# A change to a kernel

A Trainium2 kernel in raw Bass. Each change is traced through the code before it is run; then its result is given, and at the end why.

## The inputs

From the reference program:

~~~python
D_MODEL = 1024
BATCH = 1
SEQ = 512
DEPTH = 2
N_MIXERS = 2
SSM_GROUP = 16
SSM_GROUPS = D_MODEL // SSM_GROUP
SSM_STATE = 64
CONV_WIDTH = 3
FFN_HIDDEN = ((8 * D_MODEL + 3 * 256 - 1) // (3 * 256)) * 256
N_SSM_LAYERS = (DEPTH + 1) // 2
N_CONV_LAYERS = DEPTH // 2
RMS_EPS = 1e-6
DT_MIN = 1e-3
DT_MAX = 1e-1
N_ATTN_LAYERS = (DEPTH + 1) // 2
N_HGRN_LAYERS = DEPTH // 2
ATTN_HEAD_DIM = 64
ATTN_HEADS = D_MODEL // ATTN_HEAD_DIM
DILATED_PATTERNS = ((128, 1), (512, 4), (2048, 16))
N_GROUPS = len(DILATED_PATTERNS)
ROPE_THETA = 10000.0
HGRN_EXPAND = 128
HGRN_HEADS = D_MODEL // HGRN_EXPAND
HGRN_DK = HGRN_EXPAND
HGRN_DV = D_MODEL // HGRN_HEADS
HGRN_CHUNK = 64
D_FF = 4 * D_MODEL
LN_EPS = 1e-5
DEEPNORM_ALPHA = (2 * DEPTH) ** 0.25
DEEPNORM_BETA = (8 * DEPTH) ** -0.25
F32 = jnp.float32
_drawn_inputs = setup_inputs
def setup_inputs(seed=0):
    out = dict(first_inputs(seed))
    for name, value in second_inputs(seed + 1).items():
        if name != "x":
            out[name + "_2"] = value
    return out
def setup_inputs(seed=0):
    import zlib
    import numpy as np
    out = dict(_drawn_inputs(seed))
    spreads = {}
    factors = {'norm1_g': 4.498,
     'norm2_g': 6.319,
     'b_ada': 2.91,
     'ssm_a_re': 64.0,
     'ssm_a_im': 47.384,
     'ssm_log_step': 55.64,
     'ssm_b_re': 64.0,
     'ssm_b_im': 64.0,
     'ssm_c_re': 64.0,
     'ssm_c_im': 64.0,
     'final_g': 2.819,
     'hgrn_norm_g_2': 24.077,
     'lb_logits_2': 8.0}
    for name, (base, spread) in spreads.items():
        noise = np.random.default_rng([zlib.crc32(name.encode()), seed]).standard_normal(out[name].shape)
        drawn = base * np.exp(spread * noise) if base else spread * noise
        out[name] = __import__('jax').numpy.asarray(drawn.astype(out[name].dtype))
    for name, factor in factors.items():
        out[name] = (out[name] * factor).astype(out[name].dtype)
    return out
~~~

## The kernel

This version passes the check below. Parts that the changes do not touch are left out, as marked.

~~~python
import itertools
import math
from contextlib import ExitStack
import numpy as np
from concourse import mybir
from concourse.alu_op_type import AluOpType as ALU
F32 = mybir.dt.float32
F32R = mybir.dt.float32r
BF16 = mybir.dt.bfloat16
I32 = mybir.dt.int32
ACT = mybir.ActivationFunctionType
AX = mybir.AxisListType
P = 128
D = 1024
T = 512
# ... lines 16 to 20 left out
CL = 8
NC_S5 = T // CL
# ... lines 23 to 49 left out
HB = ((6, 0), (6, 0), (6, 4), (6, 4))
# ... lines 51 to 61 left out
    before = 0 if n == 1 else 10 + 12 * (n - 2)
# ... lines 63 to 67 left out
    before = 0 if n == 1 else 7 + 9 * (n - 2)
# ... lines 69 to 85 left out
def build(nc, xT, xU, cT, cC, adap, adaw, bada, norms, s5a, s5bc, s5d, wstream, convw, lnp, hgn, lbl,
          rot, masks, hmask, consts, jsel, gsel, out):
    with ExitStack() as ctx:
# ... lines 89 to 93 left out
        X = sb("X", [P, KT, T])
        cst = sb("cst", [P, 3 * P + 4])
        ident, ones_d, ones_h = cst[:, 0:P], cst[:, P:2 * P], cst[:, 2 * P:3 * P]
        MODS = sb("MODS", [P, 96])
# ... lines 98 to 112 left out
        PS = ctx.enter_context(nc.psum_tensor("PS", [P, 8, 512], F32))
# ... lines 114 to 116 left out
        etmp = sb("etmp", [P, 2, 8, 4, 16], c=s5)
# ... lines 118 to 122 left out
        S5A = sb("S5A", [P, 3, 32], c=s5)
        BM = sb("BM", [P, 2, 64], c=s5)
        prmi = sb("prmi", [P, 32], I32, c=s5)
        XU = sb("XU", [P, 64, NC_S5], c=s5)
        BC = sb("BC", [P, 4, 32, 16], c=s5)
        RHO = sb("RHO", [P, 32, NC_S5], c=s5)
        CS = sb("CS", [P, 2, 32, NC_S5], c=s5)
# ... lines 130 to 139 left out
        prm = sb("prm", [P, 24, 32], c=s5)
        AP_ = sb("AP_", [P, 2, 9, 32], c=s5)
        QP = sb("QP", [P, 2, 8, 32], c=s5)
# ... lines 143 to 146 left out
        U_s = sb("U_s", [P, 2, 8, NC_S5], c=s5)
        rt = sb("rt", [P, 2, 4 * NC_S5], c=s5)
        Xin = sb("Xin", [P, 2, 4, NC_S5 + 1], c=s5)
# ... lines 150 to 173 left out
        QKT = ([QKb[x // 2][:, x % 2, :] for x in range(6)], [QK[:, x, :] for x in range(6)])
# ... lines 175 to 198 left out
        SS = sb("SS", [P, 7, P], c=hg)
# ... lines 200 to 211 left out
        xu_in, xu2_in = sem("xu_in"), sem("xu2_in")
# ... lines 213 to 218 left out
        acc_ready = sem("acc_ready")
        free_act = sem("free_act")
        free_dve = sem("free_dve")
        out_done = sem("out_done")
        v_ord = sem("v_ord")
        a_ord = sem("a_ord")
        nm_x = sem("nm_x")
        nm_sq = sem("nm_sq")
        nm_sa = sem("nm_sa")
        nm_mm = sem("nm_mm")
        nm_xs = sem("nm_xs")
        nm_mean = sem("nm_mean")
        nm_v = sem("nm_v")
        nm_r0 = sem("nm_r0")
        nm_t = sem("nm_t")
        nm_h = sem("nm_h")
        nm_l = sem("nm_l")
        nm_xb = sem("nm_xb")
        acc_half = sem("acc_half")
        class Order:
            def __init__(self, eng, s):
                self.eng, self.s, self.n = eng, s, 0
            def step(self, ins):
                ins.then_inc(self.s, 1)
                self.n += 1
            def sync(self):
                self.eng.wait_ge(self.s, self.n)
            def link(self, ins):
                self.step(ins)
# ... lines 248 to 254 stand in the diff
        hid_h = sem("hid_h")
        hid_l = sem("hid_l")
        at_s = {n: sem("at_" + n) for n in (
            "swap",
            "qf",
            "swf",
            "qk",
            "v0t",
            "v0x",
            "v0",
            "v",
            "s",
            "max",
            "p",
            "pn",
            "pt",
            "ptc",
            "o",
            "otl")}
        def by_block(a, f):
            return a[:, 256 * f:256 * f + 256].rearrange("p (b r n) -> p r b n", b=4, r=2)
        def by_class2(a, f):
            return a[:, 256 * f:256 * f + 256].rearrange("p (r b n) -> p r b n", r=2, b=4)
        def w_part(w, wa, p, h, n):
            if P_ATTN <= p < P_ATTNO:
                return wa[p % 2][:, h * n:(h + 1) * n]
            return w[:, p % 2, h * HALF:h * HALF + n]
        def w_high(p, h, n):
            return w_part(Wh, WhA, p, h, n)
        def w_low(p, h, n):
# ... lines 285 to 287 left out
        hg_s = {n: sem("hg_" + n) for n in (
# ... lines 289 to 313 left out
            "gh",
            "gl")}
# ... lines 316 to 318 left out
        def qcoef(t, c):
            return QP[:, c, :, 4 * t:4 * t + 4].rearrange("p j (i o) -> p i j o", o=1).broadcast_to([P, 4, 8, 16])
        QPP = PS[:, 0, 0:384].rearrange("p (c j i) -> p c j i", c=2, j=8)
        def qcoef_ps(t, c):
            return QPP[:, c, :, 4 * t - 8:4 * t - 4].rearrange("p j (i o) -> p i j o", o=1).broadcast_to([P, 4, 8, 16])
        def bmat(t, c):
            return BC[:, c, 4 * t:4 * t + 4, :].rearrange("p i (o h) -> p i o h", o=1).broadcast_to([P, 4, 8, 16])
# ... lines 326 to 333 left out
        def _(sp):
            sp.dma_start(S5A[:, :, :], s5a).then_inc(s5a_in, 16)
# ... lines 336 to 349 left out
            sp.dma_start(XU[:, 0:16, :], xU[:, 0:16, :]).then_inc(xu_in, 16)
# ... lines 351 to 394 left out
        def _(pe):
# ... lines 396 to 412 left out
            for k in range(N_ADA_PE):
                if k == N_ADA_PE - 2:
# ... lines 415 to 417 left out
                    for j in range(CL):
                        last = mm(PS[:, 5, 0:NC_S5], JS[:, j, :], rr[:, j, :], start=j == 0, stop=j == CL - 1)
# ... lines 420 to 429 left out
            pe.wait_ge(s5_s["row"], 1)
            for j in range(4):
                last = mm(PS[:, 4, 4 * j:4 * j + 4], arow[:, j * P:(j + 1) * P], ident.rearrange("p (a x) -> p a x", a=4)[:, :, 0], start=True, stop=True)
            last.then_inc(s5_s["col"], 1)
            def s5_transposes(t, c):
                pe.wait_ge(s5_s[("f", "f1")[c]], t + 1)
# ... lines 436 to 440 left out
            def s5_lags(t):
                b = t % 2
                pe.wait_ge(s5_s["bb"], t + 1)
# ... lines 444 to 458 left out
            def s5_increments(t):
# ... lines 460 to 462 left out
                if t:
                    pe.wait_ge(s5_s["xin"], t)
# ... lines 465 to 476 left out
            for t in range(KT):
# ... lines 478 to 483 left out
                pe.wait_ge(s5_s["xin"], t + 1)
                if t:
                    pe.wait_ge(s5_s["yi"], t)
                for i in range(4):
                    for c in range(2):
                        for e in range(2):
                            r = slice(64 * e, 64 * e + 64)
                            last = mm(PS[r, 5, i * P:(i + 1) * P], Xin[r, c, i, 0:NC_S5], Et[r, b, c, :, i, :], start=c == 0, stop=c == 1)
                last.then_inc(s5_s["inter"], 1)
# ... lines 493 to 495 left out
                pe.wait_ge(s5_s["us"], t + 1)
                if t:
                    pe.wait_ge(s5_s["gl"], t)
# ... lines 499 to 505 left out
                pe.wait_ge(s5_s["yi"], t + 1)
# ... lines 507 to 568 left out
            def swiglu(p0, n, name):
                h0 = HID[name]
                p, done = p0, 0
# ... lines 572 to 585 left out
            def sq_relu(p0, n, name):
                h0 = HID[name]
                for ci in range(4):
                    for j in range(4):
                        p = p0 + 4 * ci + j
# ... lines 591 to 616 left out
            for j in range(3):
                product(P_SSM + j, j % 2, KT, 4, Gh, Gl, by_k=j == 0,
                        ready=(lambda k: pe.wait_ge(s5_s["gl"], k + 1)) if j == 0 else None)
# ... lines 620 to 643 left out
            def attn_k(p, m, bank, k):
                c0 = k * 384 + m * P
                o = PS[:, bank, :]
# ... lines 647 to 717 left out
            def outputs(un, r):
# ... lines 719 to 724 left out
                def one(h, v, j, lo, hi, start=False, stop=False):
                    return mm(PS[64 * h:64 * h + 64, 6, r * P + lo:r * P + hi], v[:, 64 * h:64 * h + 64], PT[h][:, j * P + lo:j * P + hi],
# ... lines 727 to 730 left out
                for w, (lo, hi) in ((0, (0, 64)), (2, (64, 96)), (1, (96, P))):
                    for hf in range(2):
                        for h in range(2):
                            last = one(h, V0[:, 2 * w + hf, :], hf, lo, hi, stop=hf == 1)
# ... lines 735 to 787 left out
            def hg_tile(part, m, bank, ks, inc=0):
                p, w, c = part
                s = p % 2
                for k in ks:
                    c0 = (k // 4) * HALF + (k % 4) * w + c + m * P
                    o = PS[:, bank, :]
# ... lines 794 to 798 left out
            def hg_values(part, r, bank, inc=0):
                p, w, c = part
                s = p % 2
                tk = slice(r * P, (r + 1) * P)
                o = PS[:, bank + r // 2, (r % 2) * 256:(r % 2) * 256 + 256]
# ... lines 804 to 912 left out
            def out_fill(i):
                if i == 0:
                    pe.wait_ge(split_l, 2 * P_HGRNO + 2)
                    pe.wait_ge(hg_s["sf"], 4 * 4)
                    pe.wait_ge(hg_s["gl"], 6)
# ... lines 918 to 925 left out
            for k in (6, 7):
                pe.wait_ge(hg_s["gl"], k + 1)
# ... lines 928 to 935 left out
        def _(act):
# ... lines 937 to 1007 left out
            A(csb[:, :, :], cs[:, :].rearrange("p (k o) -> p k o", o=1).broadcast_to([P, KT, 32]), ACT.Silu).then_inc(s5_s["cact"], 1)
# ... lines 1009 to 1011 left out
            act.wait_ge(s5_s["prm_v"], 1)
            A(PS[:, 0, 0:224], PH[:, :, :].rearrange("p k i -> p (k i)"), ACT.Sin).then_inc(s5_s["prm_a"], 1)
            A(SH[:, :, :], PH[:, :, :], ACT.Sin, scale=0.5).then_inc(s5_s["prm_a"], 1)
# ... lines 1015 to 1022 left out
            act.wait_ge(s5_s["prm_v"], 2)
            nc.scalar.copy(RHO[:, :, 1:], prm[:, 12, :].rearrange("p (i o) -> p i o", o=1).broadcast_to([P, 32, NC_S5 - 1])).then_inc(rho_done, 1)
            act.wait_ge(s5_s["rn"], 1)
            nc.scalar.copy(PS[:, 2, :], Rn[:, :]).then_inc(s5_s["rnp"], 1)
            act.wait_ge(ada_pe, N_ADA_PE)
            nc.scalar.copy(arow[:, :], PS[:, 3, :]).then_inc(s5_s["row"], 1)
            def s5_ft(t):
# ... lines 1030 to 1036 left out
                nc.scalar.copy(Bb[:, t % 2].rearrange("p c (i h) -> p c i h", i=4), Ft[:, t % 2, :, :, 0, :]).then_inc(s5_s["bb"], 1)
            def s5_u(t):
                act.wait_ge(s5_s["xr"], t + 1)
                A(u_s[:, t % 2, :], u_s[:, t % 2, :], ACT.Identity, bias=AB_f[:, 1, t:t + 1]).then_inc(s5_s["us"], 1)
            def s5_uu(t):
                if t == 0:
                    act.wait_ge(s5_s["abu"], 1)
                act.wait_ge(s5_s["xu"], t + 1)
                for g in range(8):
                    last = A(U_s[:, t % 2, g, :], U_s[:, t % 2, g, :], ACT.Identity, scale=AB_U[:, g, t:t + 1], bias=AB_U[:, g, 8 + t:9 + t])
                last.then_inc(s5_s["u"], 1)
            s5_ft(0)
            s5_uu(0)
            s5_u(0)
            s5_uu(1)
            for t in range(KT):
                if t + 1 < KT:
                    s5_ft(t + 1)
                act.wait_ge(s5_s["inter"], t + 1)
                if t:
                    act.wait_ge(s5_s["y"], t)
                nc.scalar.copy(Yi[:, :, :, :].rearrange("p j g h -> p g j h"),
                               PS[:, 5, :].rearrange("p (g j h) -> p g j h", g=4, j=8)).then_inc(s5_s["yi"], 1)
                if t + 1 < KT:
                    s5_u(t + 1)
                if t + 2 < KT:
                    s5_uu(t + 2)
                act.wait_ge(s5_s["y"], t + 1)
                o.link(A(PS[:, 7, :], PS[:, 7, :], ACT.Gelu_apprx_tanh))
                nc.scalar.copy(Gh[:, t, :], PS[:, 7, :]).then_inc(s5_s["gh"], 1)
                if t == KT - 2:
                    split(0, half_width(0))
            act.wait_ge(s5_s["gl"], KT)
            for j in range(4):
# ... lines 1071 to 1086 left out
                if j < 3:
                    act.wait_ge(hid_t, 2 * j + 2)
                    act.sem_inc(free_act, 1)
# ... lines 1090 to 1105 left out
            act.sem_inc(free_act, 1)
# ... lines 1107 to 1112 left out
            def act_free(n_hid_t):
                act.wait_ge(hid_t, n_hid_t)
                act.sem_inc(free_act, 1)
# ... lines 1116 to 1130 left out
            def down_pair(p):
                ahead(p)
                act.sem_inc(free_act, 1)
            def swiglu(p0):
                p = p0
# ... lines 1136 to 1164 left out
            def attn_swap(un, i):
# ... lines 1166 to 1169 left out
                for a in range(4):
                    ins = nc.scalar.copy(swp[i % 2][32 * a:32 * a + 32, :], PS[32 * (a ^ 1):32 * (a ^ 1) + 32, attn_bank(un, i), :])
                ins.then_inc(at_s["swap"], 1)
# ... lines 1173 to 1194 left out
            def attn_v0(un):
                for i, lo, hi in ((9, 0, 4), (10, 4, 6)):
                    act.wait_ge(at_s["v0x"], 2 * un + i - 8)
                    nc.scalar.copy(V0[:, lo:hi, :].rearrange("p j e -> p (j e)"), PS[:, attn_bank(un, i), 0:(hi - lo) * P]).then_inc(at_s["v0"], 1)
            for un in range(8):
                p = P_ATTN + 3 * un
                for i in range(9):
                    if i == 0:
                        if un:
                            attn_v12(un - 1, 8)
                            attn_v0(un - 1)
                            act.sem_inc(free_act, 3)
# ... lines 1207 to 1221 left out
            act.sem_inc(free_act, 2)
# ... lines 1223 to 1229 left out
            act.sem_inc(free_act, 1)
            act.sem_inc(free_act, 1)
            down_pair(P_ATTNO + 1)
            norm(5, lambda k: LNP[:, 1, k:k + 1])
            def sq_relu(p0):
                for ci in range(4):
                    for j in range(4):
                        p = p0 + 4 * ci + j
# ... lines 1238 to 1243 left out
            def hg_gates(un):
                fp, qp, vp = (x[0] for x in hgrn_parts(un))
                if un:
                    act.wait_ge(hg_s["gl"], 2 * un)
# ... lines 1248 to 1274 left out
            def hg_copy_values(un):
                pv = hgrn_parts(un)[2][0]
                bank = 4 if un else 6
# ... lines 1278 to 1280 left out
                nc.scalar.copy(HV[:, :, :], PS[:, bank:bank + 2, :].rearrange("p b (r e) -> p (b r) e", r=2)).then_inc(hg_s["v"], 1)
            def hg_core(un, p2, p3):
# ... lines 1283 to 1298 left out
                for h in range(2):
# ... lines 1300 to 1304 left out
                    nc.scalar.copy(Gh[:, g, :], Hon[:, :]).then_inc(hg_s["gh"], 1)
# ... lines 1306 to 1313 left out
            act.sem_inc(free_act, P_HGRNO - P_HGRN)
            hg_core(3, P_HGRNO + 1, None)
            act.sem_inc(free_act, 1)
# ... lines 1317 to 1321 left out
        def _(dve):
            o = Order(dve, v_ord)
            V_ = nc.vector
            TT, TS, STT = V_.tensor_tensor, V_.tensor_scalar, V_.scalar_tensor_tensor
            link, step, sync = o.link, o.step, o.sync
            def low(p, widths):
                s = p % 2
                for h in range(2):
                    dve.wait_ge(split_h, 2 * p + h + 1)
                    w = w_high(p, h, widths[h]).bitcast(F32)
                    TT(w_low(p, h, widths[h]), raw[:, h, 0:widths[h]], w, ALU.subtract).then_inc(split_l, 1)
            def low_half(p, h):
                dve.wait_ge(split_h, 2 * p + h + 1)
                w = half_width(p)[h]
                TT(w_low(p, h, w), raw[:, h, 0:w], w_high(p, h, w).bitcast(F32), ALU.subtract).then_inc(split_l, 1)
# ... lines 1337 to 1344 left out
            pr = [prm[:, i, :] for i in range(24)]
            MAGIC = 12582912.0
            n, r, q, m, s = pr[12], pr[13], pr[14], pr[15], pr[7]
            lr, dt, li = pr[0], pr[1], S5A[:, 1, :]
            step(TS(lr, S5A[:, 0, :], -1e-4, None, ALU.min))
            step(TS(m, S5A[:, 2, :], -87.3, None, ALU.is_ge))
            link(TS(r, S5A[:, 2, :], -87.0, 88.0, ALU.max, ALU.min))
            step(TT(pr[17], lr, lr, ALU.mult))
            link(TS(q, r, 1.0 / math.log(2.0), MAGIC, ALU.mult, ALU.add))
            step(TT(pr[16], li, li, ALU.mult))
            link(TS(n, q, -MAGIC, None, ALU.add))
            step(TT(pr[17], pr[17], pr[16], ALU.add))
            link(STT(r, n, -0.693359375, r, ALU.mult, ALU.add))
            step(V_.reciprocal(pr[17], pr[17]))
            link(STT(r, n, 2.12194440e-4, r, ALU.mult, ALU.add))
            step(TS(prmi[:, :], n, 127.0, 8388608.0, ALU.add, ALU.mult))
            link(TS(q, r, 1.0 / 5040, 1.0 / 720, ALU.mult, ALU.add))
# ... lines 1362 to 1368 left out
            x, ang, trn = pr[2], pr[6], pr[5]
            turns, angles = prm[:, 18:24, :], PH[:, 1:7, :]
            step(TT(x, lr, dt, ALU.mult))
            link(TT(pr[4], li, dt, ALU.mult))
            step(TS(m, x, -87.3, None, ALU.is_ge))
            step(TS(r, x, -87.0, 88.0, ALU.max, ALU.min))
            link(TS(trn, pr[4], 1.0 / (2 * math.pi), MAGIC, ALU.mult, ALU.add))
            step(TS(q, r, 1.0 / math.log(2.0), MAGIC, ALU.mult, ALU.add))
            link(TS(trn, trn, -MAGIC, None, ALU.add))
            step(TS(n, q, -MAGIC, None, ALU.add))
            link(STT(ang, trn, -c1, pr[4], ALU.mult, ALU.add))
# ... lines 1380 to 1383 left out
            step(TS(prmi[:, :], n, 127.0, 8388608.0, ALU.add, ALU.mult))
            step(TS(q, r, 1.0 / 5040, 1.0 / 720, ALU.mult, ALU.add))
            for k in range(1, 7):
                step(TS(PH[:, k, :], ang, float(2 ** (k + 2)), None, ALU.mult))
            step(TS(PH[:, 0, :], ang, 3.1415925, -3.1415925, ALU.min, ALU.max))
            sync()
            step(TT(s, m, prmi[:, :].bitcast(F32), ALU.mult))
            step(TT(q, q, r, ALU.mult))
            link(TS(turns, angles, 1.0 / (2 * math.pi), MAGIC, ALU.mult, ALU.add))
            step(STT(q, q, 1.0 / 120, r, ALU.add, ALU.mult))
            link(TS(turns, turns, -MAGIC, None, ALU.add))
            step(STT(q, q, 1.0 / 24, r, ALU.add, ALU.mult))
            link(STT(angles, turns, -c1, angles, ALU.mult, ALU.add))
            step(STT(q, q, 1.0 / 6, r, ALU.add, ALU.mult))
            link(STT(angles, turns, -c2h, angles, ALU.mult, ALU.add))
            step(STT(q, q, 0.5, r, ALU.add, ALU.mult))
            link(STT(angles, turns, -(c2 - c2h), angles, ALU.mult, ALU.add))
            TS(angles, angles, 3.1415925, -3.1415925, ALU.min, ALU.max).then_inc(s5_s["prm_v"], 1)
            link(STT(q, q, 1.0, r, ALU.add, ALU.mult))
            link(STT(pr[3], q, 1.0, s, ALU.add, ALU.mult))
            link(TT(pr[12], pr[3], pr[3], ALU.mult))
            link(TT(pr[12], pr[12], pr[12], ALU.mult))
            TT(pr[12], pr[12], pr[12], ALU.mult).then_inc(s5_s["prm_v"], 1)
            step(V_.memset(RHO[:, :, 0:1], 0.0))
            step(V_.memset(CS[:, 0, :, 0:1], 1.0))
            step(V_.memset(Xin[:, :, :, 0:1], 0.0))
            link(V_.memset(CS[:, 1, :, 0:1], 0.0))
            dve.wait_ge(s5_s["prm_a"], 2)
            rot_s = PS[:, 0, 0:448].rearrange("p (x k i) -> p x k i", x=2, k=7)
            sin, cos = rot_s[:, 0, 0, :], rot_s[:, 1, 0, :]
            link(TT(SH[:, :, :], SH[:, :, :], SH[:, :, :], ALU.mult))
            link(TS(rot_s[:, 1], SH[:, :, :], -2.0, 1.0, ALU.mult, ALU.add))
            ar, ai = AP_[:, 0, :, :], AP_[:, 1, :, :]
            step(V_.memset(ar[:, 0, :], 1.0))
# ... lines 1418 to 1456 stand in the diff
                    return a.rearrange("p (o i) c -> p o i c", o=1).broadcast_to([P, 2, w, n])
                y = rot_s[:, :, k + 1, lo:hi].rearrange("p x (i o) -> p x i o", o=1).broadcast_to([P, 2, w, n])
                p0 = PS[:, 6:8, :].rearrange("p b n -> p (b n)")[:, 0:2 * w * n].rearrange("p (x i c) -> p x i c", x=2, i=w)
                p1 = ct[:, 0:2 * w * n].rearrange("p (x i c) -> p x i c", x=2, i=w)
                step(TT(p0, both(CS[:, 0, lo:hi, 0:n]), y, ALU.mult))
# ... lines 1462 to 1471 stand in the diff
            dve.wait_ge(s5_s["rn"], 1)
            def s5_u(t):
                if t >= 2:
                    dve.wait_ge(s5_s["fir"], t - 1)
                STT(u_s[:, t % 2, :], X[:, t, :], AB_f[:, 0, t:t + 1], PS[:, 2, :], ALU.mult, ALU.mult).then_inc(s5_s["xr"], 1)
            def s5_uu(t):
                if t >= 2:
                    dve.wait_ge(s5_s["inc"], t - 1)
                if t == 2:
                    dve.wait_ge(xu2_in, 16)
                TT(U_s[:, t % 2], XU[:, 8 * t:8 * t + 8, :], PS[:, 0, 448:].rearrange("p (o c) -> p o c", o=1).broadcast_to([P, 8, NC_S5]),
                   ALU.mult).then_inc(s5_s["xu"], 1)
            def s5_kf(t):
                dve.wait_ge(s5_s["kx"], t + 1)
                if t:
                    dve.wait_ge(s5_s["fir"], t)
                link(TT(Kf[:, :, :], PS[:, 3, :].rearrange("p (l n) -> p l n", l=8), BM[:, 0:1, :].broadcast_to([P, 8, 64]), ALU.mult))
                STT(Kf[:, 0, :], BM[:, 1, :], S5D[:, t:t + 1], Kf[:, 0, :], ALU.mult, ALU.add).then_inc(s5_s["kf"], 1)
            def s5_f1(t):
                b = t % 2
                p0 = PS[:, 6, :].rearrange("p (i j h) -> p i j h", i=4, j=8)
                p1 = rt[:, :, :].rearrange("p x n -> p (x n)").rearrange("p (i j h) -> p i j h", i=4, j=8)
                coef = qcoef_ps if t >= 2 else qcoef
                step(TT(p0, coef(t, 0), bmat(t, 1), ALU.mult))
                link(TT(p1, coef(t, 1), bmat(t, 0), ALU.mult))
                if t >= 2:
                    dve.wait_ge(s5_s["tr"], 2 * t - 2)
                    dve.wait_ge(s5_s["bb"], t - 1)
                TT(Ft[:, b, 1], p0, p1, ALU.add).then_inc(s5_s["f1"], 1)
                dve.wait_ge(s5_s["f1"], t + 1)
            fl = "p i c -> p (i c)"
            def s5_states(t):
                def twice(a):
                    return a.rearrange("p (o n) -> p o n", o=1).broadcast_to([P, 2, 4 * NC_S5])
                co, si = (twice(CS[:, x, 4 * t:4 * t + 4, :].rearrange(fl)) for x in range(2))
                rho = RHO[:, 4 * t:4 * t + 4, :].rearrange(fl)
                S, Q = (PS[:, bank, :].rearrange("p (x n) -> p x n", x=2) for bank in (4, 6))
                dve.wait_ge(s5_s["inc"], t + 1)
                step(TT(Q, S, co, ALU.mult))
                step(TT(rt[:, :, :], S, si, ALU.mult))
                sync()
                step(TT(Q[:, 0], Q[:, 0], rt[:, 1], ALU.add))
                step(TT(Q[:, 1], Q[:, 1], rt[:, 0], ALU.subtract))
                sync()
                for c in range(2):
                    step(V_.tensor_tensor_scan(S[:, c], rho, Q[:, c], 0.0, ALU.mult, ALU.add))
                sync()
                step(TT(Q, S, co, ALU.mult))
                step(TT(rt[:, :, :], S, si, ALU.mult))
                sync()
                if t:
                    dve.wait_ge(s5_s["inter"], t)
                q, r2 = ([a[:, x].rearrange("p (i c) -> p i c", i=4) for x in range(2)] for a in (Q, rt))
                step(TT(Xin[:, 0, :, 1:], q[0], r2[1], ALU.subtract))
                step(TT(Xin[:, 1, :, 1:], q[1], r2[0], ALU.add))
                sync()
                dve.sem_inc(s5_s["xin"], 1)
            def s5_low(t):
# ... lines 1530 to 1540 stand in the diff
            step(TT(PS[:, 4, 40:48].rearrange("p (a j) -> p j a", a=2), sums[:, :, 0:2], bias[:, :, 0:2], ALU.add))
            link(TT(PS[:, 4, 24:32].rearrange("p (a j) -> p j a", a=2), sums[:, :, 2:4], bias[:, :, 2:4], ALU.add))
            link(STT(PS[:, 4, 32:40], PS[:, 4, 24:32], 1.0, NRM[:, 0, :], ALU.add, ALU.mult))
# ... lines 1544 to 1551 stand in the diff
            dve.wait_ge(s5_s["rnp"], 1)
            dve.wait_ge(x_in, 16)
            s5_u(0)
            double(5, 16, 32)
            link(V_.tensor_copy(QPP[:, :, :, :], QP[:, :, :, 8:32]))
# ... lines 1557 to 1563 stand in the diff
                if t:
                    s5_low(t - 1)
                if t == KT - 1:
                    s5_kf(t)
                    low(0, half_width(0))
                if t + 1 < KT:
                    s5_u(t + 1)
                if t + 2 < KT:
                    s5_uu(t + 2)
                if t + 2 < KT:
                    s5_f1(t + 2)
                if t + 1 < KT:
                    s5_states(t + 1)
            s5_low(KT - 1)
            def ada2(a):
                dve.wait_ge(ada2_in[a % 2], 16 * (a // 2 + 1))
                for m in range(2):
                    w = adab[:, a % 2, m * D:(m + 1) * D]
                    x = 2 * ADA2[a] + m
                    ins = STT(w, w, 1.0, c_act2[:, :], ALU.mult, ALU.mult, accum_out=MODS[:, x:x + 1])
                    if m:
                        ins.then_inc(ada2_used, 1)
                    else:
                        step(ins)
            def add_square(n, k, h=0):
                f = first_halved(n)
                c = slice(0, T) if k < f else half(h)
                dve.wait_ge(nm_sq, squares_done(n, k, h))
                if k > 1:
                    dve.wait_ge(nm_sa, square_adds_done(n, k - 1, h))
                TT(SQA[:, c], SQA[:, c], sq[:, k % 2, c], ALU.add).then_inc(nm_sa, 1)
            for j in range(4):
# ... lines 1596 to 1604 left out
                if j == 3:
                    link(TT(MODS[:, 24:40], MODS[:, 24:40], bada2[:, 8:24], ALU.add))
                    link(STT(AM[:, 1, :], MODS[:, 32:40], 1.0, NRM[:, 1, :], ALU.add, ALU.mult))
                    dve.sem_inc(s5_s["mods"], 1)
# ... lines 1609 to 1622 left out
                dve.sem_inc(free_dve, 1)
# ... lines 1624 to 1639 left out
            def rstd(n, h):
                gain, bias, eps = NORM[n]
                ln, b, c = LN_INDEX.get(n), norm_bank(n, h), half(h)
                if ln is not None:
                    dve.wait_ge(nm_mean, 2 * ln + h + 1)
                    link(V_.tensor_copy(mu[:, c], PS[:, b + 1, c]))
# ... lines 1646 to 1648 left out
                    for k in range(AHEAD):
                        step(TT(tmp[:, k % 4, c], X[:, k, c], mu[:, c], ALU.subtract))
                else:
                    dve.wait_ge(nm_mm, 8 + halves_done(n, h))
                    TS(nv[:, 2, c], PS[:, b, c], eps, None, ALU.add).then_inc(nm_v, 1)
                dve.wait_ge(nm_r0, 1 + halves_done(n, h))
                newton(Rn[:, c], nv[:, 2, c], nv[:, 0, c], nv[:, 1, c])
            def scaled(n, k, h):
# ... lines 1657 to 1659 left out
                if n in LN_INDEX:
                    if k >= AHEAD:
                        if n == 8 and k >= 4:
                            dve.wait_ge(nm_l, normed_done(8, k - 4, h))
                        link(TT(t, X[:, k, c], mu[:, c], ALU.subtract))
# ... lines 1665 to 1669 left out
            def lowp(n, k, h):
# ... lines 1671 to 1676 left out
                if bias is None:
                    TT(class_half(Hl[:, k, :], h), X[:, k, c].rearrange("p (n r) -> p n r", r=4), class_half(hh, h), ALU.subtract).then_inc(nm_l, 1)
                else:
                    STT(Hl[:, k, c], tmp[:, k % 4, c], bias(k), hh[:, c], ALU.add, ALU.subtract).then_inc(nm_l, 1)
# ... lines 1681 to 1697 left out
            dve.sem_inc(free_dve, 1)
# ... lines 1699 to 1701 left out
            def last_down(p, n, add):
                ln = LN_INDEX.get(n)
                def tiles(k, h):
# ... lines 1705 to 1716 left out
                    if ln is not None:
                        for x in (k, k + 1) if k == 4 else (k,):
                            dve.wait_ge(nm_x, tiles_done(n, x, h))
                            sync()
                            ins = TT(nv[:, 0, c], nv[:, 0, c], X[:, x, c], ALU.add)
                            if x < KT - 2:
                                step(ins)
                            else:
                                ins.then_inc(nm_xs, 1)
# ... lines 1726 to 1739 left out
                dve.sem_inc(free_dve, 1)
# ... lines 1741 to 1749 left out
            def hidden_out(t, g):
                dve.wait_ge(hid_h, t + 1)
                TT(Gl[:, g, :], tmp[:, t % 4, :], Gh[:, g, :].bitcast(F32), ALU.subtract).then_inc(hid_l, 1)
            def up_swiglu(p, g0):
# ... lines 1754 to 1760 left out
                dve.sem_inc(free_dve, 1)
# ... lines 1762 to 1765 left out
            def down(p, m0, add, final=None, ln=False, fetch=True):
                if fetch:
                    ahead(p)
                for m in range(4):
                    dve.wait_ge(acc_ready, 4 * p + m + 1)
                    ins = add(m0 + m, PS[:, 4 * (p % 2) + m, :], slice(0, T))
                    if final is None:
                        step(ins)
                        continue
                    ins.then_inc(nm_x, 1)
# ... lines 1776 to 1784 left out
                dve.sem_inc(free_dve, 1)
            def gated(g2):
                return lambda k, ps, c: STT(X[:, k, c], ps, MODS[:, g2 + k:g2 + k + 1], X[:, k, c], ALU.mult, ALU.add)
            def swiglu(p0, g2, n):
                p = p0
                for tiles in DFF_CHUNKS0:
# ... lines 1791 to 1799 left out
                    for d in range(2):
                        if tiles == DFF_CHUNKS0[2] and d == 1:
                            if n == 2:
# ... lines 1803 to 1806 left out
                                dve.sem_inc(s5_s["mods"], 1)
# ... lines 1808 to 1837 left out
            def sq_relu(p0, n):
                for ci in range(4):
                    for j in range(2):
                        p = p0 + 4 * ci + j
# ... lines 1842 to 1846 left out
                        dve.sem_inc(free_dve, 1)
# ... lines 1848 to 1851 left out
                    for d in range(2):
                        if ci == 3 and d == 1:
                            last_down(p0 + 4 * ci + 3, n, deepnorm2(False))
                        else:
                            down(p0 + 4 * ci + 2 + d, 4 * d, deepnorm(ci == 0, 16 * (LN_INDEX[n])), n if ci == 3 else None, True)
            swiglu(P_FFN_A, 40, 2)
            dve.wait_ge(late_in, 16 * 4)
            TT(LB[:, 2, :], LB[:, 1, :], LB[:, 0, :], ALU.subtract).then_inc(lb_diff, 1)
            link(V_.memset(CVb[:, 0:2], 0.0))
            for j in range(8):
# ... lines 1862 to 1868 left out
                link(TS(tmp[:, 3, :], CVb[:, 2:], CW[:, 2, j:j + 1], None, ALU.mult))
# ... lines 1870 to 1873 left out
                dve.sem_inc(free_dve, 1)
                dve.wait_ge(hid_h, t + 1)
                TT(Gl[:, j, :], tmp[:, 3, :], Gh[:, j, :].bitcast(F32), ALU.subtract).then_inc(hid_l, 1)
# ... lines 1877 to 1882 left out
            def attn_rot(un, i):
# ... lines 1884 to 1891 left out
                if i == 1:
                    for f in range(2):
                        ins = TT(by_block(QKT[un % 2][1], f), by_class2(tmp[:, 0, :], f), by_class2(tmp[:, 1, :], f), ALU.add)
                        if f == 0:
                            step(ins)
                    ins.then_inc(at_s["qk"], 1)
# ... lines 1898 to 1901 left out
            def attn_max(un, r):
                dve.wait_ge(at_s["s"], 4 * un + r + 1)
                for h in range(2):
                    j = 2 * (r % 2) + h
                    V_.tensor_tensor_reduce(Pr[h][:, :], PS[:, 4 + h, :], MK[:, r, :], -0.125, 3.0e38, ALU.add, ALU.min, sm[:, 0, j:j + 1]).then_inc(at_s["max"], 1)
            def attn_weights(un, r):
                for h in range(2):
                    j = 2 * (r % 2) + h
                    dve.wait_ge(at_s["p"], 8 * un + 2 * r + h + 1)
                    link(V_.reciprocal(sm[:, 1, j:j + 1], sm[:, 1, j:j + 1]))
                    TS(Pr[h][:, :], Pr[h][:, :], sm[:, 1, j:j + 1], None, ALU.mult).then_inc(at_s["pn"], 1)
            def attn_out(un):
                dve.wait_ge(at_s["o"], 4 * un + 4)
                src = PS[:, 6, :].rearrange("p (r n) -> p r n", r=4)
                hi = Gh[:, un, :].rearrange("p (n r) -> p r n", r=4)
                link(V_.tensor_copy(hi, src))
                TT(Gl[:, un, :].rearrange("p (n r) -> p r n", r=4), src, hi.bitcast(F32), ALU.subtract).then_inc(at_s["otl"], 1)
            for un in range(8):
# ... lines 1920 to 1931 left out
                dve.sem_inc(free_dve, 3 if un < 7 else 2)
# ... lines 1933 to 1939 left out
            dve.sem_inc(free_dve, 1)
# ... lines 1941 to 1945 left out
            def hg_gates(un):
                for h in range(2):
# ... lines 1948 to 1950 left out
                    TS(Hf[h][:, :], Hf[h][:, :], oml, lb, ALU.mult, ALU.add).then_inc(hg_s["f"], 1)
                    dve.wait_ge(hg_s["sf"], 4 * un + 2 * h + 2)
                    TS(Hkd[h][:, :], Hemb[h][:, :], oml, None, ALU.mult).then_inc(hg_s["k1"], 1)
                if 0 < un < 3:
                    low_next(P_HGRN + 3 * un + 2)
                for h in range(2):
                    g = 2 * un + h
                    dve.wait_ge(hg_s["ln"], g + 1)
                    V_.tensor_tensor_scan(Hb[h][:, :], RST[:, :], Hf[h][:, :], 0.0, ALU.mult, ALU.add).then_inc(hg_s["b"], 1)
                    dve.wait_ge(hg_s["b"], g + 1)
                    bb = Hb[h][:, :].rearrange("p (c i) -> p c i", i=64)
                    TT(Hf[h][:, :].rearrange("p (c i) -> p c i", i=64), bb[:, :, 63:64].broadcast_to([P, 8, 64]), bb, ALU.subtract).then_inc(hg_s["bd"], 1)
# ... lines 1963 to 1980 left out
            def hg_states(un, h):
# ... lines 1982 to 1985 left out
                link(V_.tensor_copy(SS[:, 0, :], PS[:, HB[un][h], 0:P]))
                for c in range(1, 7):
                    ins = STT(SS[:, c, :], SS[:, c - 1, :], Heb[h][:, 64 * c + 63:64 * c + 64], PS[:, HB[un][h] + c % 2, (c // 2) * P:(c // 2) * P + P],
                              ALU.mult, ALU.add)
                    if c < 6:
                        link(ins)
                    else:
                        ins.then_inc(hg_s["st"], 1)
            def hg_variance(un, h):
# ... lines 1995 to 1997 left out
                TS(Hv[h][:, :], PS[:, HO[un][h] + 1, :], RMS_EPS, None, ALU.add).then_inc(hg_s["v2"], 1)
# ... lines 1999 to 2005 left out
            def hg_low(un, h):
                g = 2 * un + h
                dve.wait_ge(hg_s["gh"], g + 1)
                TT(Gl[:, g, :], Hon[:, :], Gh[:, g, :].bitcast(F32), ALU.subtract).then_inc(hg_s["gl"], 1)
                dve.wait_ge(hg_s["gl"], g + 1)
# ... lines 2011 to 2015 left out
                    g = 2 * un + h
                    dve.wait_ge(hg_s["a"], g + 1)
                    TT(Ham[h][:, :], PS[:, 2 + h, :], HM[:, :, :].rearrange("p r i -> p (r i)"), ALU.mult).then_inc(hg_s["am"], 1)
                hg_states(un, 1)
                hg_variance(un, 0)
                low_half(p3, 0)
                hg_normed(un, 0)
                hg_variance(un, 1)
                low_half(p3, 1)
                hg_low(un, 0)
                hg_normed(un, 1)
                hg_low(un, 1)
            low_next(P_HGRN + 1)
            hg_gates(0)
            for un in range(3):
                hg_core(un, P_HGRN + 3 * un + 3, P_HGRN + 3 * un + 4)
                hg_gates(un + 1)
            dve.wait_ge(hg_s["qd"], 8)
            dve.sem_inc(free_dve, P_HGRNO - P_HGRN)
            hg_core(3, None, P_HGRNO + 1)
            down(P_HGRNO, 0, deepnorm(True, 32), 7, True, False)
            last_down(P_HGRNO + 1, 7, deepnorm2(True, 32))
            sq_relu(P_FFN_D, 8)
        @block.gpsimd
        def _(pool):
            g_ = nc.gpsimd
            n = [0]
            def link(ins):
                ins.then_inc(pord, 1)
                n[0] += 1
# ... lines 2046 to 2051 stand in the diff
                    pool.wait_ge(s5_s["f"], t)
                link(TTg(ftmp[:, 0], qcoef(t, 0), bmat(t, 0), ALU.mult))
                link(TTg(ftmp[:, 1], qcoef(t, 1), bmat(t, 1), ALU.mult))
                if t >= 2:
                    pool.wait_ge(s5_s["tr"], 2 * t - 2)
                    pool.wait_ge(s5_s["bb"], t - 1)
                TTg(Ft[:, b, 0], ftmp[:, 0], ftmp[:, 1], ALU.subtract).then_inc(s5_s["f"], 1)
            def s5_e(t):
                b, i0 = t % 2, 4 * t
                def coef(c):
                    return AP_[:, c, 1:, i0:i0 + 4].rearrange("p j (i o) -> p j i o", o=1).broadcast_to([P, 8, 4, 16])
                def mat(m):
                    return m[:, i0:i0 + 4, :].rearrange("p (o i) h -> p o i h", o=1).broadcast_to([P, 8, 4, 16])
                cr, ci = BC[:, 2], BC[:, 3]
                pool.wait_ge(s5_s["e"] if t else s5_s["nc"], max(t, 1))
                link(TTg(etmp[:, 0], coef(0), mat(cr), ALU.mult))
                link(TTg(etmp[:, 1], coef(1), mat(ci), ALU.mult))
                if t >= 2:
                    pool.wait_ge(s5_s["kx"], t - 1)
                    pool.wait_ge(s5_s["inter"], t - 1)
                link(TTg(Et[:, b, 0], etmp[:, 0], etmp[:, 1], ALU.subtract))
# ... lines 2073 to 2079 stand in the diff
                if t + 1 < KT:
                    s5_f(t + 1)
                s5_e(t)
            pool.wait_ge(s5_s["gl"], KT)
            pool.wait_ge(s5_s["y"], KT)
            pool.dma_start(c_act2[:, :], cT).then_inc(c2_in, 16)
            pool.dma_start(bada2[:, :], bada[:, 16:96]).then_inc(c2_in, 16)
            for a in range(len(ADA2)):
                if a >= 2:
                    pool.wait_ge(ada2_used, a - 1)
                pool.dma_start(adab[:, a % 2, :], adaw[ADA2[a] - N_ADA_PE]).then_inc(ada2_in[a % 2], 16)
def layout(x, c, norm1_g, norm2_g, w_ada, b_ada, ssm_a_re, ssm_a_im, ssm_log_step, ssm_b_re, ssm_b_im, ssm_c_re, ssm_c_im,
           ssm_d, ssm_w_out, conv_w_in, conv_w, conv_w_out, w_ffn_in, w_ffn_out, final_g, attn_w_in_2, attn_w_out_2,
           hgrn_w_in_2, hgrn_w_out_2, hgrn_norm_g_2, lb_logits_2, ln_mix_g_2, ln_mix_b_2, ln_ffn_g_2, ln_ffn_b_2,
           ffn_w_up_2, ffn_w_down_2):
    f = np.float32
    def col(v):
        v = np.asarray(v).reshape(*np.shape(v)[:-1], KT, P)
        return np.ascontiguousarray(np.moveaxis(v, -1, 0))
    x = np.asarray(x)[0]
    a = {}
    a["xT"] = np.ascontiguousarray(x.T.reshape(KT, P, T).transpose(1, 0, 2))
    a["xU"] = np.ascontiguousarray(x.reshape(NC_S5, CL, 64, 16)[:, ::-1].transpose(1, 3, 2, 0).reshape(P, 64, NC_S5))
    a["cT"] = np.ascontiguousarray(np.broadcast_to(np.asarray(c), (P, D)))
    a["cC"] = np.ascontiguousarray(np.asarray(c).reshape(KT, P).T)
    a["adap"] = np.ascontiguousarray(np.asarray(w_ada)[0][:, 0:HALF].reshape(KT, P, HALF))
    wa1 = np.asarray(w_ada).transpose(0, 2, 1).reshape(2 * N_ADA, 2, P, D).transpose(0, 2, 1, 3).reshape(2 * N_ADA, P, HALF)
    a["adaw"] = np.ascontiguousarray(wa1[N_ADA_PE:])
    a["bada"] = np.ascontiguousarray(np.asarray(b_ada).reshape(96, P).T)
    n1, n2 = np.asarray(norm1_g), np.asarray(norm2_g)
    a["norms"] = col(np.stack([n1[0], n2[0], n1[1], n2[1], np.asarray(final_g)]))
# ... lines 2111 to 2115 left out
    ls = np.broadcast_to(np.asarray(ssm_log_step)[0][:, None], (64, 64))
# ... lines 2117 to 2119 left out
    a["s5d"] = col(np.asarray(ssm_d)[0])
# ... lines 2121 to 2174 left out
    a["convw"] = col(np.asarray(conv_w)[0])
    mg, mb, fg, fb = (np.asarray(v) for v in (ln_mix_g_2, ln_mix_b_2, ln_ffn_g_2, ln_ffn_b_2))
    a["lnp"] = col(np.stack([mg[0], mb[0], fg[0], fb[0], mg[1], mb[1], fg[1], fb[1]]))
    a["hgn"] = col(np.asarray(hgrn_norm_g_2)[0])
    a["lbl"] = col(np.asarray(lb_logits_2))
# ... lines 2180 to 2230 left out
~~~

## The check

Each version is built for the chip and then run in the instruction-level simulator with its race detector on. The run must end, and the outputs must be finite and agree with the reference within bounds. A version can fail by a data race, a semaphore race, a deadlock, NaN or inf, wrong values, a read of memory that it has not written, or a refusal by the build. The simulator fills memory that was never written with NaN and refuses most reads of bytes that still belong to an earlier tile.

## Change 1, to the kernel above

~~~diff
--- before.py
+++ after.py
@@ -248,7 +248,7 @@
                 self.sync()
         s5_s = {n: sem("s5_" + n) for n in (
             "fir", "mods", "cact", "ab", "sel", "rn", "ru", "abu", "tab", "e", "f", "tr", "ftc", "kx", "kf", "inc",
-            "xin", "inter", "yi", "y", "gh", "gl", "xr", "us", "xu", "u", "f1", "row", "col", "rnp", "bb", "nc", "prm_a", "prm_v")}
+            "xin", "inter", "yi", "y", "gh", "gl", "xr", "us", "xu", "u", "f1", "row", "col", "rnp", "bb", "nc", "prm_a", "prm_v", "rot1")}
         lb_diff, lb_done = sem("lb_diff"), sem("lb_done")
         hid_t = sem("hid_t")
         hid_f = sem("hid_f")
@@ -1418,39 +1418,7 @@
             step(V_.memset(ai[:, 0, :], 0.0))
             step(TT(ar[:, 1, :], pr[3], cos, ALU.mult))
             link(TT(ai[:, 1, :], pr[3], sin, ALU.mult))
-            part = etmp[:, :, :, :, :].rearrange("p c l i h -> p (c l i h)").rearrange("p (x j i) -> p x j i", x=4, i=32)
-            def products4(xr, xi, yr, yi, n):
-                step(TT(part[:, 0, 0:n], xr, yr, ALU.mult))
-                step(TT(part[:, 1, 0:n], xi, yi, ALU.mult))
-                step(TT(part[:, 2, 0:n], xr, yi, ALU.mult))
-                link(TT(part[:, 3, 0:n], xi, yr, ALU.mult))
-            def sums2(dr, di, n):
-                step(TT(dr, part[:, 0, 0:n], part[:, 1, 0:n], ALU.subtract))
-                link(TT(di, part[:, 2, 0:n], part[:, 3, 0:n], ALU.add))
-            def rep(x, n):
-                return x.rearrange("p (o i) -> p o i", o=1).broadcast_to([P, n, 32])
-            def square(n):
-                products4(ar[:, 1:n + 1, :], ai[:, 1:n + 1, :], rep(ar[:, n, :], n), rep(ai[:, n, :], n), n)
-            def squared(n):
-                sums2(ar[:, n + 1:2 * n + 1, :], ai[:, n + 1:2 * n + 1, :], n)
-            step(TS(pr[16], ar[:, 1, :], -1.0, None, ALU.add))
-            square(1)
-            step(TT(pr[18], pr[16], lr, ALU.mult))
-            step(TT(pr[19], ai[:, 1, :], li, ALU.mult))
-            step(TT(pr[20], ai[:, 1, :], lr, ALU.mult))
-            step(TT(pr[21], pr[16], li, ALU.mult))
-            squared(1)
-            step(TT(pr[18], pr[18], pr[19], ALU.add))
-            step(TT(pr[20], pr[20], pr[21], ALU.subtract))
-            square(2)
-            step(TT(QP[:, 0, 0, :], pr[18], pr[17], ALU.mult))
-            step(TT(QP[:, 1, 0, :], pr[20], pr[17], ALU.mult))
-            squared(2)
-            square(4)
-            squared(4)
-            products4(ar[:, 1:8, :], ai[:, 1:8, :], rep(QP[:, 0, 0, :], 7), rep(QP[:, 1, 0, :], 7), 7)
-            sums2(QP[:, 0, 1:8, :], QP[:, 1, 1:8, :], 7)
-            dve.sem_inc(s5_s["tab"], 1)
+            TS(pr[16], ar[:, 1, :], -1.0, None, ALU.add).then_inc(s5_s["rot1"], 1)
             def double(k, lo, hi):
                 n, w = 1 << k, hi - lo
                 def both(a):
@@ -1462,10 +1430,11 @@
                 link(TT(p1, both(CS[:, 1, lo:hi, 0:n]), y, ALU.mult))
                 step(TT(CS[:, 0, lo:hi, n:2 * n], p0[:, 1], p1[:, 0], ALU.subtract))
                 link(TT(CS[:, 1, lo:hi, n:2 * n], p0[:, 0], p1[:, 1], ALU.add))
+            for k in range(4):
+                double(k, 0, 32)
             dve.wait_ge(nm_mm, 8)
             TS(PS[:, 7, :], PS[:, 7, :], RMS_EPS, None, ALU.add).then_inc(nm_v, 1)
-            for k in range(4):
-                double(k, 0, 32)
+            double(4, 0, 16)
             dve.wait_ge(nm_r0, 1)
             link(STT(yv[:, :], yv[:, :], -0.5, PS[:, 7, :], ALU.mult, ALU.mult))
             STT(Rn[:, :], yv[:, :], 1.5, PS[:, 5, :], ALU.add, ALU.mult).then_inc(s5_s["rn"], 1)
@@ -1530,11 +1499,15 @@
                 dve.wait_ge(s5_s["gh"], t + 1)
                 TT(Gl[:, t, :], PS[:, 7, :], Gh[:, t, :].bitcast(F32), ALU.subtract).then_inc(s5_s["gl"], 1)
             dve.wait_ge(bc_in, 16)
+            dve.wait_ge(s5_s["tab"], 1)
             s5_f1(0)
-            double(4, 0, 32)
+            double(4, 16, 32)
+            double(5, 0, 16)
             dve.wait_ge(s5_s["ru"], 1)
-            step(V_.tensor_copy(PS[:, 0, 448:], PS[:, 5, 0:NC_S5]))
-            double(5, 0, 16)
+            link(V_.tensor_copy(PS[:, 0, 448:], PS[:, 5, 0:NC_S5]))
+            dve.wait_ge(xu_in, 16)
+            s5_uu(0)
+            s5_f1(1)
             dve.wait_ge(consts_in, 16 * 6)
             dve.wait_ge(s5_s["col"], 1)
             sums, bias = PS[:, 4, 0:16].rearrange("p (j a) -> p j a", j=4), bada_s[:, 0:16].rearrange("p (a j) -> p j a", a=4)
@@ -1544,8 +1517,6 @@
             step(V_.tensor_copy(AB_f[:, :, :].rearrange("p a t -> p (a t)"), PS[:, 4, 32:48]))
             TT(ABg[:, :, :], PS[:, 4, 32:48].rearrange("p (o x) -> p o x", o=1).broadcast_to([P, 8, 16]),
                GS[:, P:].rearrange("p (g o) -> p g o", o=1).broadcast_to([P, 8, 16]), ALU.mult).then_inc(s5_s["ab"], 1)
-            dve.wait_ge(xu_in, 16)
-            s5_uu(0)
             dve.wait_ge(s5_s["sel"], 1)
             V_.tensor_copy(AB_U[:, :, :].rearrange("p g a -> p (g a)"), PS[:, 5, P:2 * P]).then_inc(s5_s["abu"], 1)
             sync()
@@ -1557,7 +1528,6 @@
             s5_uu(1)
             dve.wait_ge(rho_done, 1)
             s5_states(0)
-            s5_f1(1)
             for t in range(KT):
                 if t < KT - 1:
                     s5_kf(t)
@@ -2046,6 +2016,44 @@
                 pool.wait_ge(pord, n[0])
             pord = sem("pool_ord")
             TTg = g_.tensor_tensor
+            def step(ins):
+                ins.then_inc(pord, 1)
+                n[0] += 1
+            ar, ai = AP_[:, 0, :, :], AP_[:, 1, :, :]
+            pr, lr, li = [prm[:, i, :] for i in range(24)], prm[:, 0, :], S5A[:, 1, :]
+            part = etmp[:, :, :, :, :].rearrange("p c l i h -> p (c l i h)").rearrange("p (x j i) -> p x j i", x=4, i=32)
+            def products4(xr, xi, yr, yi, n):
+                step(TTg(part[:, 0, 0:n], xr, yr, ALU.mult))
+                step(TTg(part[:, 1, 0:n], xi, yi, ALU.mult))
+                step(TTg(part[:, 2, 0:n], xr, yi, ALU.mult))
+                link(TTg(part[:, 3, 0:n], xi, yr, ALU.mult))
+            def sums2(dr, di, n):
+                step(TTg(dr, part[:, 0, 0:n], part[:, 1, 0:n], ALU.subtract))
+                link(TTg(di, part[:, 2, 0:n], part[:, 3, 0:n], ALU.add))
+            def rep(x, n):
+                return x.rearrange("p (o i) -> p o i", o=1).broadcast_to([P, n, 32])
+            def square(n):
+                products4(ar[:, 1:n + 1, :], ai[:, 1:n + 1, :], rep(ar[:, n, :], n), rep(ai[:, n, :], n), n)
+            def squared(n):
+                sums2(ar[:, n + 1:2 * n + 1, :], ai[:, n + 1:2 * n + 1, :], n)
+            pool.wait_ge(s5_s["rot1"], 1)
+            square(1)
+            step(TTg(pr[18], pr[16], lr, ALU.mult))
+            step(TTg(pr[19], ai[:, 1, :], li, ALU.mult))
+            step(TTg(pr[20], ai[:, 1, :], lr, ALU.mult))
+            step(TTg(pr[21], pr[16], li, ALU.mult))
+            squared(1)
+            step(TTg(pr[18], pr[18], pr[19], ALU.add))
+            step(TTg(pr[20], pr[20], pr[21], ALU.subtract))
+            square(2)
+            step(TTg(QP[:, 0, 0, :], pr[18], pr[17], ALU.mult))
+            step(TTg(QP[:, 1, 0, :], pr[20], pr[17], ALU.mult))
+            squared(2)
+            square(4)
+            squared(4)
+            products4(ar[:, 1:8, :], ai[:, 1:8, :], rep(QP[:, 0, 0, :], 7), rep(QP[:, 1, 0, :], 7), 7)
+            sums2(QP[:, 0, 1:8, :], QP[:, 1, 1:8, :], 7)
+            pool.sem_inc(s5_s["tab"], 1)
             def s5_f(t):
                 b = t % 2
                 if t:
@@ -2073,7 +2081,6 @@
                 link(TTg(etmp[:, 0], coef(0), mat(nC[:, 1]), ALU.mult))
                 link(TTg(etmp[:, 1], coef(1), mat(nC[:, 0]), ALU.mult))
                 TTg(Et[:, b, 1], etmp[:, 0], etmp[:, 1], ALU.add).then_inc(s5_s["e"], 1)
-            pool.wait_ge(s5_s["tab"], 1)
             pool.wait_ge(bc_in, 16)
             s5_f(0)
             for t in range(KT):
~~~

### Trace

1. The hunks, in order.
 - Semaphore list: adds `"rot1"` to `s5_s`.
 - DVE: the power and coefficient tables (`part` in `etmp`, `ar`/`ai` in `AP_`, `pr[18..21]`, `QP`) and `sem_inc(s5_s["tab"])` go. `pr[16]` is now written with an increment of `rot1`.
 - DVE: `double(0..3, 0, 32)` moves ahead of `wait_ge(nm_mm, 8)`. `double(4, 0, 16)` goes between the `nm_v` write and the `nm_r0` wait. Banks 0, 6, 7, `CS` and `ct` are touched.
 - DVE: a wait on `tab` before `s5_f1(0)`. `double(4, 16, 32)` and `double(5, 0, 16)` go before `ru`. The copy to `PS[:, 0, 448:]` becomes a `link`. `s5_uu(0)` and `s5_f1(1)` follow it.
 - DVE: the old positions of `s5_uu(0)` and `s5_f1(1)` go.
 - Pool: a new `step`, the tables on Pool, and `tab` from Pool. Its own wait on `tab` goes.

2. Are the inputs of the Pool tables complete when `rot1` reaches 1? Pool reads `ar[1]`, `ai[1]`, `pr[16]`, `pr[17]`, `lr` = `prm[:, 0]` and `li` = `S5A[:, 1]`. `ar[1]` is a `step` and `ai[1]` a `link`, whose wait covers every counted DVE instruction so far, the reciprocal into `pr[17]` and the `min` into `lr` included. `pr[16]` carries `rot1` itself. DVE has already read `S5A[:, 1]` in completed instructions. The increment is engine-attached, so it fires on completion. Closed.

3. Can Pool overwrite something DVE or ACT still reads? Pool writes `pr[18..21]`, which were part of `turns = prm[:, 18:24]`. Their last reader is the third `link(STT(angles, turns, ...))`, waited for before `rot1`. ACT reads `prm[:, 12, :]` for `RHO`, other bytes. `PH` is a separate tensor. In the printed lines DVE touches no `prm` after `pr[16]`. Closed for the printed accesses.

4. Pool's internal order. Pool `link` increments `pord` and waits for `n[0]`; `step` raises both without waiting.
 - `square(1)`: three steps and a link, wait `pord` >= 4.
 - Products into `pr[18..21]`: 5 to 8. `squared(1)`: 9 and a link at 10, so all products and `ar[2]`, `ai[2]` are complete.
 - `pr[18] + pr[19]` and `pr[20] - pr[21]`: 11, 12. `square(2)` reads powers 1, 2 and writes `part`, whose old readers ended at 10; its link waits for 16.
 - `QP[0]` for both components reads `pr[18]`, `pr[20]` and `pr[17]`: 17, 18. `squared(2)` waits for 20 and gives powers 3, 4.
 - `square(4)` waits for 24, `squared(4)` for 26 with powers 5 to 8. The last `products4` reads powers 1 to 7 and `QP[0]`, complete since 20, and waits for 30. `sums2` waits for 32.
 - `pool.sem_inc(s5_s["tab"], 1)` is issued after that wait.
 The Trainium skill's GPSIMD page warns that consecutive Pool instructions are no barrier between cores. Each read of a Pool result here follows a completion wait, and all operands stay on their own partitions. Do the parameters named `n` hide the counter? `step` and `link` resolve `n` in the block where it is the list, not in `products4`. Closed.

5. Legality on Pool. `etmp` has 2*8*4*16 = 1024 elements per partition, and `part` needs 4*8*32 = 1024. With n = 7 the last slice is `0:7` of 8. Powers reach index 8 of 9. `AP_`, `QP`, `prm`, `S5A` and `etmp` are all from `sb`; the PSUM `sin`/`cos` products stay on DVE, so Pool never touches PSUM. The operations are fp32 multiply, add and subtract. `etmp` is later written by `s5_e(0)` on Pool after `pord` 32.

6. Who relies on `tab`? Pool reads `QP` and `AP_` after its own waits. DVE reads `QP` in `s5_f1(0)`, now behind `dve.wait_ge(s5_s["tab"], 1)`; `s5_f1(1)` and the `QPP` copy follow. Does this wait form a cycle? Pool needs only `rot1`, which DVE issues much earlier. Pool's other waits, such as `bc_in`, come after `tab`. No cycle. One increment still takes `tab` to 1, so a left-out waiter sees the same count.

7. Bank footprint of the moved doubles. `p0` takes 2*w*n columns starting at bank 6. For k = 0, 1, 2, 3 with w = 32 that is 64, 128, 256, 512: bank 6 only. PE may still be adding the norm into bank 7, which is another bank. `double(4, 0, 16)` needs 2*16*16 = 512, again bank 6, while ACT may read bank 7 for `nm_r0`. `double(4, 16, 32)` takes bank 6. `double(5, 0, 16)` takes 1024, banks 6 and 7, but it comes after `nm_r0` and after the linked `STT` that read `PS[:, 7, :]`. Closed for bank 7.

8. Does anything else hold bank 6 before `nm_mm` reaches 8? The early PE lines are left out, and so are some ACT lines. Printed early accesses are bank 0 (`ACT.Sin`), bank 3 (`arow` source), bank 7 (norm), bank 5 (`Rn` input), and bank 2 (after `rn`). None is bank 6. This stays a residual risk, not a finding.

9. Recurrence of `CS`. `double(k)` reads columns 0 to n-1 and writes n to 2n-1. Groups 0 to 15 receive k = 4 and then k = 5. Groups 16 to 31 receive k = 4 from `double(4, 16, 32)` and k = 5 from the remaining `double(5, 16, 32)`. Its `y` is `rot_s[:, :, k + 1]`, at most index 6 of 7. `rot_s` columns 0:448 are overwritten by the `QPP` copy only after the last double. The column-0 memsets were linked. Each double ends on a link, so no later one reads early.

10. `s5_f1(0)` uses bank 6 and `rt`; its final wait `f1` >= 1 completes it before `double(4, 16, 32)` writes bank 6. `s5_f1(1)` follows `double(5, 0, 16)`, which ended linked. With t = 1 it uses `qcoef` in SBUF, so it does not need the not-yet-filled `QPP`, and it writes `Ft[:, 1, 1]`, the unused slot. `BC` is covered by `bc_in`. It waits for `f1` >= 2 before `s5_states(0)` reuses bank 6 and `rt`. In the loop t = 0 still calls `s5_f1(2)`, and the count goes to 3.

11. `s5_uu(0)` reads `PS[:, 0, 448:]` right after its write. The copy is now a `link`, so the read is ordered; the skill's VectorE page says DRAIN alone would not make it safe. `XU[:, 0:8]` lies in the first DMA of 16 groups, behind `wait_ge(xu_in, 16)`. ACT uses `xu` only after `abu`, as its code orders. Does removing `s5_uu(0)` between the `ABg` write and the `sel` wait lose an order? At t = 0 it contains no wait, so none is lost; the `xu_in` wait moved with it. PE's `sel` product at bank 5 follows `ab`, after the linked read of `PS[:, 5, 0:NC_S5]`.

12. Weighing. Every printed new dependence has a wait. The riskiest new access is DVE reading `QP` written by another engine, closed by `dve.wait_ge(s5_s["tab"], 1)` behind Pool's `pord` 32. The earlier use of bank 6 is the one point resting partly on lines left out; the arithmetic is unchanged apart from its engine. The forecast is that the version passes.

Verdict before the run: it passes the check (chance of passing: 86 in 100).

### Result

The version passed the check. It also gave the right result on a Trainium2 chip.

## Why change 1 passed

A near version failed with a data race:

~~~text
RaceCondition: Single-core race (core 0)
WRITE(PS) without proper synchronization with prior op WRITE(PS) which is DVE instruction #88, but this WRITE is only synchronized with DVE instructions through #87.
Prior Instruction I-18923 : DVE TensorScalarPtr wait:S[nm_mm]>=8 out=[dt.float32@PS_set+3584:[[4096, 128], [1, 512]]] in=[dt.float32@PS_set+3584:[[4096, 128], [1, 512]], 0.000001] op0=AluOpType.add reverse0=False op1=AluOpType.bypass reverse1=False apply_transpose=False is_tensor_scalar_addr=False is_scalar_tensor_tensor=False is_tensor_tensor_scan=False negate_second_output=False  update:S[nm_v]++1
[cut]
~~~

From that version to this one:

~~~diff
--- before.py
+++ after.py
@@ -1420,10 +1420,10 @@
             link(TT(ai[:, 1, :], pr[3], sin, ALU.mult))
             TS(pr[16], ar[:, 1, :], -1.0, None, ALU.add).then_inc(s5_s["rot1"], 1)
-            def double(k, lo, hi, bank=6):
+            def double(k, lo, hi):
                 n, w = 1 << k, hi - lo
                 def both(a):
                     return a.rearrange("p (o i) c -> p o i c", o=1).broadcast_to([P, 2, w, n])
                 y = rot_s[:, :, k + 1, lo:hi].rearrange("p x (i o) -> p x i o", o=1).broadcast_to([P, 2, w, n])
-                p0 = PS[:, bank:bank + 2 if w * n > 256 else bank + 1, :].rearrange("p b n -> p (b n)")[:, 0:2 * w * n].rearrange("p (x i c) -> p x i c", x=2, i=w)
+                p0 = PS[:, 6:8, :].rearrange("p b n -> p (b n)")[:, 0:2 * w * n].rearrange("p (x i c) -> p x i c", x=2, i=w)
                 p1 = ct[:, 0:2 * w * n].rearrange("p (x i c) -> p x i c", x=2, i=w)
                 step(TT(p0, both(CS[:, 0, lo:hi, 0:n]), y, ALU.mult))
@@ -1435,5 +1435,5 @@
             dve.wait_ge(nm_mm, 8)
             TS(PS[:, 7, :], PS[:, 7, :], RMS_EPS, None, ALU.add).then_inc(nm_v, 1)
-            double(4, 0, 32)
+            double(4, 0, 16)
             dve.wait_ge(nm_r0, 1)
             link(STT(yv[:, :], yv[:, :], -0.5, PS[:, 7, :], ALU.mult, ALU.mult))
@@ -1502,4 +1502,5 @@
             dve.wait_ge(s5_s["tab"], 1)
             s5_f1(0)
+            double(4, 16, 32)
             double(5, 0, 16)
             dve.wait_ge(s5_s["ru"], 1)
~~~

The easiest place to break is the `double` placed between `TS(PS[:, 7, :], ...).then_inc(nm_v, 1)` and `dve.wait_ge(nm_r0, 1)`. That TS increments `nm_v`, and no printed DVE wait stands between it and the first TT of that `double` to cover its completion.

The first TT of `double` writes `2 * w * n` fp32 columns from bank 6. The passing line `double(4, 0, 16)` gives 2 * 16 * 16 = 512 columns, exactly bank 6, so bank 7 stays with the norm. The near version had `double(4, 0, 32)`: 2 * 32 * 16 = 1024 columns, banks 6 and 7.

Its message names the prior write at `PS_set+3584` = 7 * 512, with `wait:S[nm_mm]>=8` and `update:S[nm_v]++1`, which is that TS. It is #88, and the later write was synchronized only through #87. The later write is not named; likely it is the product into `p0`.

The remaining half, `double(4, 16, 32)`, also fits in bank 6. `double(5, 0, 16)` does reach bank 7, but only after `nm_r0` and the linked STT that reads it.

The deciding rule comes from the message: issue order on DVE does not order two writes to the same bytes. The bank widths come from the code.

The trace in hindsight. Step 7 decided it: it computed 512 columns for `double(4, 0, 16)` and kept bank 7 out of reach until after `nm_r0`. It named ACT's possible read there but not the uncounted TS write of the same bank, which is the pair the near run exposed. Step 12 ranked the `QP` read as riskiest, while the near run broke at the bank footprint. One detail is false: step 9 has the `QPP` copy overwrite columns 0:448 of bank 0, while `QPP` is `PS[:, 0, 0:384]`. Its ordering conclusion stands, since the copy still comes after the last `double`. 

Step 8 rested on left-out lines about early users of bank 6. Step 7 on ACT's read of bank 7 and step 11 on the `sel` product rested on them too. The pass settles the bank 6 doubt for the simulator; the separate chip result was right. The Pool counts recount to 4, 10, 16, 20, 24, 26, 30 and 32.

To carry over. When a scratch-writing call moves between an instruction that signals another semaphore and the wait for its answer, compute the scratch width in columns and check that it does not enter the bank that instruction writes, because without a wait or an explicit drain between that instruction and the call's first write, the two writes are not ordered.
